# A change to a kernel

A Trainium2 kernel in raw Bass. Each change is traced through the code before it is run; then its result is given, and at the end why.

## The inputs

From the reference program:

~~~python
D_MODEL = 1024
BATCH = 1
SEQ = 1024
DEPTH = 1
DEC_BATCH = 8
DEC_SEQ = 1
PAST_LEN = 8192
PAGE_SIZE = 128
N_META = 16
RET_HEADS = 4
RET_HEAD_DIM = 128
RET_W = RET_HEADS * RET_HEAD_DIM
CONV_CH = D_MODEL - RET_W
CONV_WIDTH = 31
CHUNK = 128
ROPE_BASE = 10000.0
D_FF = ((8 * D_MODEL // 3 + 255) // 256) * 256
IN_COLS = 4 * RET_W + 2 * CONV_CH
EPS = 1e-6
kernel_name = "hymba_retnet_conformer_decode_step"
_drawn_inputs = setup_inputs
def setup_inputs(seed: int = 0) -> dict:
    key = jax.random.key(seed)
    ks = jax.random.split(key, 20)
    f32 = jnp.float32
    nrm = lambda k, shape, s: jax.random.normal(k, shape, f32) * s
    gain = lambda k: 1.0 + nrm(k, (DEPTH, D_MODEL), 0.05)
    return {
        "x_prompt": nrm(ks[0], (BATCH, SEQ, D_MODEL), 1.0),
        "x_sample": nrm(ks[1], (DEC_BATCH, DEC_SEQ, D_MODEL), 1.0),
        "state_ret": nrm(ks[2], (DEPTH, DEC_BATCH, RET_HEADS, RET_HEAD_DIM, RET_HEAD_DIM), 0.1),
        "state_conv": nrm(ks[3], (DEPTH, DEC_BATCH, CONV_WIDTH - 1, CONV_CH), 0.5),
        "meta_tokens": nrm(ks[4], (N_META, D_MODEL), 1.0),
        "norm_mix_pre": gain(ks[5]),
        "norm_mix_post": gain(ks[6]),
        "norm_ffn_pre": gain(ks[7]),
        "norm_ffn_post": gain(ks[8]),
        "w_in": nrm(ks[9], (DEPTH, D_MODEL, IN_COLS), D_MODEL ** -0.5),
        "conv_w": nrm(ks[10], (DEPTH, CONV_WIDTH, CONV_CH), CONV_WIDTH ** -0.5),
        "conv_b": nrm(ks[11], (DEPTH, CONV_CH), 0.02),
        "conv_ln_g": 1.0 + nrm(ks[12], (DEPTH, CONV_CH), 0.05),
        "conv_ln_b": nrm(ks[13], (DEPTH, CONV_CH), 0.02),
        "w_out": nrm(ks[14], (DEPTH, RET_W + CONV_CH, D_MODEL), (RET_W + CONV_CH) ** -0.5),
        "w_ffn_in": nrm(ks[15], (DEPTH, D_MODEL, 2 * D_FF), D_MODEL ** -0.5),
        "w_ffn_out": nrm(ks[16], (DEPTH, D_FF, D_MODEL), D_FF ** -0.5),
    }
def setup_inputs(seed=0):
    import zlib
    import numpy as np
    out = dict(_drawn_inputs(seed))
    spreads = {}
    factors = {'conv_ln_b': 4.899}
    for name, (base, spread) in spreads.items():
        noise = np.random.default_rng([zlib.crc32(name.encode()), seed]).standard_normal(out[name].shape)
        drawn = base * np.exp(spread * noise) if base else spread * noise
        out[name] = __import__('jax').numpy.asarray(drawn.astype(out[name].dtype))
    for name, factor in factors.items():
        out[name] = (out[name] * factor).astype(out[name].dtype)
    return out
~~~

## The kernel

This version passes the check below. Parts that the changes do not touch are left out, as marked.

~~~python
from contextlib import ExitStack
import concourse.bass as bass
from concourse import mybir
ALU = mybir.AluOpType
ACT = mybir.ActivationFunctionType
AX_X = mybir.AxisListType.X
F32 = mybir.dt.float32
F32R = mybir.dt.float32r
P = 128
D = 1024
SEQ = 1024
META = 16
NS = 8
H = 4
DH = 128
RW = H * DH
CC = D - RW
CT = CC // P
CW = 31
DFF = 2816
KT = D // P
EPS = 1e-6
PAST = 8192
ROPE_BASE = 10000.0
T_IN = META + SEQ + NS
T_OUT = SEQ + NS
TILES = SEQ // P
IN_CHUNKS = [(0, 350), (350, 350), (700, T_IN - 700)]
QG_CHUNKS = [(META, 350 - META)] + IN_CHUNKS[1:]
MIX_TILES = [(0, 2), (2, 4), (4, 6), (6, 8)]
MIX_WIDTHS = (2 * P + NS, 2 * P, 2 * P, 2 * P)
SAMPLES = len(MIX_TILES)
CONV_ORDER = (0, SAMPLES, 1, 2, 3)
UPAD = CW - 1
UCOLS = UPAD + T_IN
NG = DFF // (2 * P)
SLOTS = 4
FRAW = 3
HALF = T_OUT // 2
SUBW = (HALF - 2 * P, 2 * P)
TILE_ORDER = (0, 1, 8, 2, 3, 4, 5, 6, 7)
MIX_RING = 4
RING = 7
AHEAD = 6
MIX_AHEAD = 3
CATCH_UP = {7: (10, 11), 8: (12, 13), 9: (14, 15), 10: (16,), 11: (17,), 12: (18,), 13: (19,)}
QUAD = HALF // 2
DOWN_P = (0, 1, 3, 2, 4, 6, 5)
DOWN_QUADRANT = ((0, 0), (1, 0), (0, 1), (1, 1), (1, 1), (0, 0), (1, 0))
DOWN_ACT = (0, 2, 3, 1, 0, 1, 2)
ACT_COUNT = (1, 4, 3, 2, 5, 7, 6)
ACC_LAST = 28 * (NG - 1)
FIRST_JOBS = ((0, 0), (1, 0), (0, 1), (1, 1), (0, 2), (1, 2))
N_IN = 24
N_OUT = 8
TAPS = (CT - 1) * CW
OUT_TILES = [(i * P, P) for i in range(TILES)] + [(SEQ, NS)]
MIX_PRODUCTS = {8: (-7, -6, -5), 9: (-4, -3), 10: (-2, -1)}
OPERAND = (0, 4, 2, 3, 5, 1, 6)
LAST_ORDER = (5, 7, 3, 4, 6, 1, 8, 0, 2)
DOWN_ORDER = (2, 1, 0)
DOWN_CHUNKS = ((0, 2 * P), (2 * P, HALF - P), (HALF + P, HALF - P))
Y_STEPS = (9, 12, 15, 17, 19, 21, 23)
Y_PAIRS = (0, 1, 0, 1, 0, 1, 0, 2, 1)
GAIN_PAIRS = {7: 3, 8: 2}
LEADS = 2
X_LAST = (1, 8, 3, 5, 7)
MIX_PAIR = {0: 2, 1: 0, 8: 1, 2: 3, 3: 2, 4: 1, 5: 0, 6: 2, 7: 1}
C_DECEND, C_DECMETA, C_EPS = 128, 132, 136
N_TAB = 140
def gammas():
    return [1.0 - 2.0 ** (-5.0 - h) for h in range(H)]
def build(nc, x_prompt, x_sample, state_ret, state_conv, meta, n_mix_pre, n_mix_post, n_ffn_pre,
          n_ffn_post, w_in, conv_w, conv_b, ln_g, ln_b, w_out, w_ffn_in, w_ffn_out,
          tab, tab_mask, tab_rope,
          y_prompt, y_sample, ret_prompt, conv_prompt, ret_sample, conv_sample):
    ctx = ExitStack()
    with ctx:
        def at(name, shape, off, dt=F32):
            return nc.alloc_sbuf_tensor_at(name, shape, dt, offset=off)
        def sem(name):
            return ctx.enter_context(nc.semaphore(name))
        A = (nc.sbuf_base + 31) // 32 * 32
        half_in, half_out = KT * T_IN * 4, KT * T_OUT * 4
        B = A + 2 * half_in
        C = B + 2 * half_in
        CTAIL = C + SLOTS * 4096 + SLOTS * 8192
# ... lines 88 to 99 stand in the diff
               for part in range(2)] for i in range(2)]
        es_at = A + 4 * 4096 + 2 * x1_b
        e_s1 = at("e_s1", [P, HALF], es_at)
        e_s2 = at("e_s2", [P, HALF], es_at + row_b)
        e_s3 = at("e_s3", [P, HALF], mix_at[3] + x1_b)
        junk_e = at("junk_e", [P, 8, P], es_at)
        junk_a = at("junk_a", [P, 8, P], x1_at[0][0] + 20 * P * 4)
        junk_c = at("junk_c", [P, 8, P], x1_at[1][1] + 20 * P * 4)
# ... lines 108 to 114 stand in the diff
        gT = at("gT", [P, H, T_IN], B + 12 * tile_b)
        rope = at("rope", [P, 2, T_IN], B + 12 * tile_b)
        swp = at("swp", [P, 2, 350], B + 14 * tile_b)
        rc = at("rc", [P, 2, 350], B + 15 * tile_b)
        junk0 = at("junk0", [P, D], B + 15 * tile_b)
        w2_hi = at("w2_hi", [P, SLOTS, D], B + 4 * tile_b, F32R)
        w2_lo = at("w2_lo", [P, SLOTS, D], B + 4 * tile_b + SLOTS * 4096, F32R)
        f_first = at("f_first", [P, 2, D], B + 4 * tile_b + SLOTS * T_OUT * 4)
        t_first = at("t_first", [P, 3, D // 2], B + 4 * tile_b + SLOTS * T_OUT * 4 + 2 * 4096)
        ffn_acc = at("ffn_acc", [P, KT, T_OUT], B + 4 * tile_b)
        h = [at(f"h_ring{i}", [P, D], B + 4096 * i) for i in range(3)]
        x_a = at("x_a", [P, 8, P], B + 3 * 4096)
        act_hi = at("act_hi", [P, 4, HALF], B, F32R)
        act_lo = at("act_lo", [P, 4, HALF], B + 2 * T_OUT * 4, F32R)
        x0_at = B + 4 * tile_b + KT * T_OUT * 4
        x0_end = x0_at + 28 * SUBW[0] * 4
        x0_hi = at("x0_hi", [P, 28, SUBW[0]], x0_at, F32R)
        x0_junk = at("x0_junk", [P, 28, SUBW[0]], x0_at)
        h_sc = at("h_sc", [P, D], C + 3 * 4096)
        raw = at("raw", [P, SLOTS, D], C)
        state_sb = at("state_sb", [P, H, NS, DH], C)
        w_hi = at("w_hi", [P, SLOTS, D], C + SLOTS * 4096, F32R)
        w_lo = at("w_lo", [P, SLOTS, D], C + SLOTS * 4096 + SLOTS * 4096, F32R)
        wo_raw = at("wo_raw", [P, 3, D], C + SLOTS * 4096 + SLOTS * 4096)
        q_spread = at("q_spread", [P, H * NS, H * NS], C + SLOTS * 4096 + SLOTS * 4096 + 3 * 4096)
        f_raw = at("f_raw", [P, FRAW, D], A)
        f_sum = at("f_sum", [P, 2, D // 2], A + FRAW * 4096)
        x_diff_t = at("x_diff", [P, HALF], x0_end)
        x_side_t = at("x_side", [P, HALF], x0_end + row_b)
        e_sg = at("e_sg", [P, HALF], x0_end + 2 * row_b)
        x_diff, x_side = x_diff_t[:, :], x_side_t[:, :]
        x0_lo = at("x0_lo", [P, 28, SUBW[0]], CTAIL, F32R)
        x0_sum = at("x0_sum", [P, 28, SUBW[0]], CTAIL)
        keep = CTAIL + 28 * SUBW[0] * 4
        gain_mp = at("gain_mp", [P, D], keep)
        gain_fp = at("gain_fp", [P, D], keep + 4096)
        m_sc = at("m_sc", [P, D], keep + 8192)
        ring_at = [C + (8 + i) * 4096 for i in range(4)] + [keep + i * 4096 for i in range(3)]
        w_ring = [at(f"w_ring{i}", [P, 2, D // 2], o, F32R) for i, o in enumerate(ring_at)]
        fx_hi = [at(f"fx_hi{f}", [P, D], ring_at[2 * f], F32R) for f in range(2)]
        fx_lo = [at(f"fx_lo{f}", [P, D], ring_at[2 * f + 1], F32R) for f in range(2)]
        h_fin = [at(f"h_fin{t}", [P, D], CTAIL + 4096 * t if t < 5 else x0_at + 4096 * (t - 5)) for t in range(9)]
        g_last = at("g_last", [P, D], x0_at + 4 * 4096)
        g_diag = at("g_diag", [P, KT, P], x0_at + 6 * 4096)
        sq_last = at("sq_last", [P, D], x0_at + 5 * 4096)
        mask = at("mask", [P, H, P], CTAIL)
        R = at("R", [P, 2, H, DH], CTAIL + 2048)
        ST = at("ST", [P, 2, H, P], CTAIL + 6144)
        sqj = at("sqj", [P, H, DH], CTAIL + 10240)
        kcol = at("kcol", [P, H, NS], CTAIL + 12288)
        v_s = at("v_s", [NS, H, DH], CTAIL + 14336)
        gain_pre = at("gain_pre", [P, D], CTAIL + 2048)
        sconv = at("sconv", [4 * (CW - 1), 2, CC], CTAIL + 6144)
        sprod = at("sprod", [P, CT, NS, CW - 1], CTAIL + 10240)
        cwrows = at("cwrows", [CW + 3, CC], CTAIL + 14080)
        tapp = at("tapp", [P, 2, SEQ], CTAIL + 6144)
        u = at("u", [P, CT, UCOLS], DD)
        cacc = at("cacc", [P, 2, SEQ], DD + CT * UCOLS * 4)
        yn = at("yn", [P, 2, CC], DD + CT * UCOLS * 4)
        v_rows = at("v_rows", [P, 2, RW], DD + CT * UCOLS * 4 + SEQ * 4)
        small = DD + CT * UCOLS * 4 + 2 * SEQ * 4
        t_sm = at("t_sm", [P, N_TAB], small)
        cw = at("cw", [P, CT, CW + 3], small + 608)
        ys = at("ys", [P, CT, NS], small + 1152)
        ysc = at("ysc", [P, CT, NS], small + 1280)
        st = at("st", [P, 160], small + 1408)
        nhalf = at("nhalf", [P, H], small + 2048)
        y_smp = at("y_smp", [P, KT, NS], small + 1152)
        osT = at("osT", [P, H, NS], small + 2080)
        ost = at("ost", [H * NS, DH], small + 2208)
        smix = at("smix", [P, N_OUT, NS], small + 2208)
        ident = t_sm[:, 0:P]
        last_u = R[0:CW - 1, 1].rearrange("p a n -> p (a n)")
        new_u = sqj[0:NS, :, :].rearrange("p a n -> p (a n)")
        ps = ctx.enter_context(nc.psum_tensor("ps", [P, 8, 512], F32))
        ps2 = ps[:, :, :].rearrange("p (a b) n -> p a (b n)", b=2)
        tap_acc = ps2[:, 3, :]
        s_tab, s_tab2, s_x, s_misc, s_gpre = sem("tables_in"), sem("rotation_and_mask_in"), [sem(f"x_in{t}") for t in range(9)], sem("misc_in"), sem("gain_pre_then_gain_last_in")
        s_nh = sem("neg_half_set_then_u_pad_zeroed_then_gain_diagonal_built")
        s_ss, s_var, s_rstd, s_xs, s_xT, s_xhi, s_xlo = (sem(n) for n in (
# ... lines 195 to 229 left out
        s_xa, s_xs32, s_xs14, s_shi, s_slo = (sem(n) for n in (
# ... lines 231 to 245 left out
        h_scr = nc.dram_tensor("h_scratch", [T_OUT, D], F32, kind="Internal").ap()
# ... lines 247 to 251 left out
        def pairs_before(t):
            return 0 if t < 2 else 1 if t == TILES else t // 2 + 1
# ... lines 254 to 294 left out
        def side(first):
            return ffn_acc[:, 0, HALF:T_OUT] if first else x_side
        def gate_1(first):
            return ffn_acc[:, 1, HALF:T_OUT] if first else e_sg[:, :]
# ... lines 299 to 331 left out
        def x_block(t):
# ... lines 333 to 335 left out
            if t < TILES:
                i = t // 2 - 2
                return x1[i][0], x1[i][1], x1_f[i]
# ... lines 339 to 545 left out
        def _(pool):
# ... lines 547 to 591 left out
            def spread_q():
# ... lines 593 to 596 left out
                g.tensor_copy(diagonal.rearrange("p (a n) -> p a n", a=H),
                              qT[:, :, META + SEQ:T_IN]).then_inc(s_qsp, 1)
# ... lines 599 to 619 left out
            def x_sums_14(t):
# ... lines 621 to 623 left out
                pool.wait_ge(s_xs32, 2 * pairs_before(t) + 2)
                g.tensor_tensor(xs[:, 20:24], xs[:, 16:20], xa[:, 0:4], ALU.add).then_inc(s_xs14, 1)
                g.tensor_tensor(xs[:, 24:28], xa[:, 4:8], xs[:, 16:20], ALU.subtract).then_inc(s_xs14, 1)
# ... lines 627 to 772 left out
        def _(act):
# ... lines 774 to 786 left out
            def x_hi(t):
                act.wait_ge(s_xT, t + 1)
                src = ps2[:, x_pair(t), :].rearrange("p (k n) -> p k n", k=KT)
                if t == 0:
                    s.copy(xn_hi[:, :, 0:META], src[:, :, 0:META])
                    s.copy(xn_hi[:, :, META + SEQ:T_IN], src[:, :, META:META + NS]).then_inc(s_xhi, 1)
# ... lines 793 to 1016 left out
            def x_own(t):
# ... lines 1018 to 1020 left out
                p2 = 2 * pairs_before(t)
                act.wait_ge(s_hT, place(t) + 1)
                if t % 2 == 0:
                    if p2:
                        act.wait_ge(s_xs32, p2)
                        act.wait_ge(s_xs14, p2)
# ... lines 1027 to 1030 left out
            def x_sums_hi_32(t):
                xh, _, xs = x_block(t)
                act.wait_ge(s_xs32, 2 * pairs_before(t) + 2)
                s.copy(xh[:, 12:20], xs[:, 12:20]).then_inc(s_shi, 1)
            def x_sums_hi_14(t):
                xh, _, xs = x_block(t)
                act.wait_ge(s_xs14, 2 * pairs_before(t) + 2)
# ... lines 1038 to 1185 left out
        def _(dve):
# ... lines 1187 to 1202 left out
            def x_lo(t):
                dve.wait_ge(s_xhi, t + 1)
                src = ps2[:, x_pair(t), :].rearrange("p (k n) -> p k n", k=KT)
                if t == 0:
                    v.tensor_tensor(xn_lo[:, :, 0:META], src[:, :, 0:META],
                                    xn_hi[:, :, 0:META].bitcast(F32), ALU.subtract)
                    v.tensor_tensor(xn_lo[:, :, META + SEQ:T_IN], src[:, :, META:META + NS],
                                    xn_hi[:, :, META + SEQ:T_IN].bitcast(F32), ALU.subtract).then_inc(s_xlo, 1)
# ... lines 1211 to 1314 left out
            v.tensor_scalar(kcol[:, :, :], kT[:, :, META + SEQ:T_IN], float(DH) ** -0.5, None,
# ... lines 1316 to 1358 left out
            def os_gate():
                dve.wait_ge(s_osb, 1)
                v.tensor_tensor(osT[:, :, :], ps[:, 5, 2 * P:2 * P + H * NS].rearrange("p (a n) -> p a n", a=H),
                                gT[:, :, META + SEQ:T_IN], ALU.mult).then_inc(s_osg, 1)
# ... lines 1363 to 1407 left out
                                       in1=t_sm[:, C_EPS:C_EPS + H], op0=ALU.mult, op1=ALU.add).then_inc(s_ovar, 1)
                dve.wait_ge(s_kv, n + 2)
                dve.wait_ge(s_R, n + 1)
                if n == 0:
                    dve.wait_ge(s_cpout, 16)
                for hh in range(H):
                    ins = v.scalar_tensor_tensor(out=R[:, (n + 1) % 2, hh, :], in0=R[:, n % 2, hh, :],
                                                 scalar=gam[hh] ** P, in1=ps[:, 4, hh * DH:(hh + 1) * DH],
                                                 op0=ALU.mult, op1=ALU.add)
                ins.then_inc(s_R, 1)
                if n == 5:
                    w_split_lo(N_IN)
                    w_split_lo(N_IN + 1)
                if n == 7:
                    w_split_lo(N_IN + SLOTS)
                ln_stats(n + 1)
                dve.wait_ge(s_orstd, n + 1)
                c0 = META + n * P
                v.tensor_tensor(qT[:, :, c0:c0 + P], ps[:, o_bank(n), :].rearrange("p (a n) -> p a n", a=H),
                                st[:, 32:36].unsqueeze(2).to_broadcast([P, H, DH]), ALU.mult).then_inc(s_on, 1)
                ln_shift(n + 1)
                if n >= 1:
                    ret_out(n - 1)
                if 1 <= n < 5:
                    state_update(2 * n - 1)
                if n == 5:
                    os_var()
                if n >= 5:
                    ret_lo(n - 5)
            w_split_lo(N_IN + SLOTS + 1)
            ret_out(TILES - 1)
            w_split_lo(N_IN + SLOTS + 2)
            w_split_lo(N_IN + SLOTS + 3)
            ret_lo(3)
            dve.wait_ge(s_gains, 32)
            def mix_var(o):
                n = OUT_TILES[TILE_ORDER[o]][1]
                dve.wait_ge(s_mss, o + 1)
                v.tensor_scalar(st[0:n, 105 + o:106 + o], st[0:n, 96 + o:97 + o], 1.0 / D, EPS,
                                ALU.mult, ALU.add).then_inc(s_mvar, 1)
            def mix_scale(o):
                t = TILE_ORDER[o]
                n = OUT_TILES[t][1]
                dve.wait_ge(s_mr, o + 1)
                if o >= 1:
                    dve.wait_ge(s_h, o)
                v.scalar_tensor_tensor(out=m_sc[0:n, :], in0=ps2[0:n, mix_pair(t), :],
                                       scalar=st[0:n, 114 + o:115 + o], in1=gain_mp[0:n, :],
                                       op0=ALU.mult, op1=ALU.mult).then_inc(s_mg, 1)
            def h_var(o):
                n = OUT_TILES[TILE_ORDER[o]][1]
                dve.wait_ge(s_hss, o + 1)
                v.tensor_scalar(st[0:n, 132 + o:133 + o], st[0:n, 123 + o:124 + o], 1.0 / D, EPS,
                                ALU.mult, ALU.add).then_inc(s_hvar, 1)
            def h_scale(o):
                n = OUT_TILES[TILE_ORDER[o]][1]
                dve.wait_ge(s_hr, o + 1)
                if o >= 1:
                    dve.wait_ge(s_hT, o)
                v.scalar_tensor_tensor(out=h_sc[0:n, :], in0=h[o % 3][0:n, :],
                                       scalar=st[0:n, 141 + o:142 + o], in1=gain_fp[0:n, :],
                                       op0=ALU.mult, op1=ALU.mult).then_inc(s_hs, 1)
            def x_own_lo(t):
                xh, xl, xs = x_block(t)
                n = 4 if t == TILES else P
                src = ps2[:, 3, :].rearrange("p (k n) -> p k n", k=KT)
                p2 = 2 * pairs_before(t)
                if t % 2 == 0:
                    dve.wait_ge(s_fhi, p2 + (2 if t == TILES else 1))
                    v.tensor_tensor(xl[:, 0:8], x_rows(t, src), xh[:, 0:8].bitcast(F32), ALU.subtract).then_inc(s_flo, 1)
                if t % 2 or t == TILES:
                    low = x_rows(t, src, False)
                    dve.wait_ge(s_xa, pairs_before(t) + 1)
                    dve.wait_ge(s_hT, place(t) + 1)
                    v.tensor_tensor(xs[:, 12:16], x_a[:, 0:4, 0:n], low[:, 0:4],
                                    ALU.subtract).then_inc(s_xs32, 1)
                    dve.wait_ge(s_xs32, p2 + 1)
                    dve.wait_ge(s_fhi, p2 + 2)
                    v.tensor_tensor(xs[:, 16:20], low[:, 4:8], xs[:, 12:16], ALU.subtract).then_inc(s_xs32, 1)
                    v.tensor_tensor(xl[:, 8:12], low[:, 4:8], xh[:, 8:12].bitcast(F32), ALU.subtract).then_inc(s_flo, 1)
# ... lines 1488 to 1494 stand in the diff
                dve.wait_ge(s_ohi, hi_splits(g, k))
                v.tensor_tensor(w_slot(k, 1), w_op(k, first), w_slot(k, 0).bitcast(F32),
                                ALU.subtract).then_inc(s_olo, 1)
            def u2(g, e, first, k, last):
                for ss in subs_of(first, k):
                    c = sub_cols(ss)
                    dve.wait_ge(s_pd, products(g, k, ss, first))
                    dve.wait_ge(s_s1, 4 * g + 2 * e + ss + 1)
                    if e:
                        dve.wait_ge(s_alo, 7 * g + (2 if last else 1))
                        if not last:
                            dve.wait_ge(s_asum, 4 * g + 1)
                    elif not first:
                        dve.wait_ge(s_alo, 7 * g)
                    v.tensor_tensor(e_s2[:, c], ps[:, 4 + 2 * ss, 0:SUBW[ss]], e_s1[:, c], ALU.add).then_inc(s_s2, 1)
            def u3(g, e, first, k):
                for ss in subs_of(first, k):
                    c = sub_cols(ss)
                    dve.wait_ge(s_pd, products(g, k, ss, first))
                    v.tensor_tensor(e_s3[:, c], ps[:, 4 + 2 * ss, 0:SUBW[ss]], e_s1[:, c], ALU.add).then_inc(s_s3, 1)
                for ss in subs_of(first, k):
                    c = sub_cols(ss)
                    dve.wait_ge(s_s3, 4 * g + 2 * e + ss + 1)
                    v.tensor_tensor(e_s1[:, c], ps[:, 5 + 2 * ss, 0:SUBW[ss]], e_s3[:, c], ALU.add).then_inc(s_c21, 1)
            def act2(g, e, first, k, last):
                dst = e_s3 if e or last else side(first)
                for ss in subs_of(first, k):
                    c = sub_cols(ss)
                    dve.wait_ge(s_pd, products(g, k, ss, first))
                    v.tensor_tensor(e_s3[:, c], ps[:, 1 + 2 * ss, 0:SUBW[ss]], e_s3[:, c], ALU.add).then_inc(s_c22, 1)
                for ss in subs_of(first, k):
                    c = sub_cols(ss)
                    n = 4 * g + 2 * e + ss + 1
                    dve.wait_ge(s_sgb, n)
                    dve.wait_ge(s_c22, n)
                    v.tensor_tensor(dst[:, c], e_s3[:, c], e_s1[:, c], ALU.mult).then_inc(s_p2, 1)
            def up1(g, e, first, k):
                for ss in subs_of(first, k):
                    c = sub_cols(ss)
                    dve.wait_ge(s_pd, products(g, k, ss, first))
                    v.tensor_tensor(e_s2[:, c], ps[:, 1 + 2 * ss, 0:SUBW[ss]], e_s2[:, c], ALU.add).then_inc(s_c12, 1)
            def act1(g, e, first, k):
                up1(g, e, first, k)
                for ss in subs_of(first, k):
                    c = sub_cols(ss)
                    n = 4 * g + 2 * e + ss + 1
                    dve.wait_ge(s_sga, n)
                    dve.wait_ge(s_c12, n)
                    v.tensor_tensor(e_s2[:, c], e_s2[:, c], gate_1(first)[:, c], ALU.mult).then_inc(s_p1, 1)
            def down_w_lo(g, f):
                dve.wait_ge(s_ohi, hi_splits(g, 13) + f + 1)
                v.tensor_tensor(fx_lo[f][:, :], f_raw[:, 1 + f, :], fx_hi[f][:, :].bitcast(F32),
                                ALU.subtract).then_inc(s_olo, 1)
            def product_step(g, k, first, last=False):
                e, p = part_of(k)
                if k == 7 or k == 0 and first:
                    act1(g, 0, first, k - 1)
                for q in w_ops_at(k, first, last):
                    w_op_lo(g, q, first)
                if p == 1:
                    u2(g, e, first, k, last)
                if p == 3:
                    u3(g, e, first, k)
                if p == 4:
                    act2(g, e, first, k, last)
                if k in (10, 12) and last:
                    down_w_lo(g, (k - 10) // 2)
            mix_var(0)
            mix_var(1)
            mix_var(2)
            mix_scale(0)
            mix_scale(1)
            h_var(0)
            h_scale(0)
            mix_scale(2)
            h_var(1)
            mix_var(3)
            h_var(2)
            mix_scale(3)
            h_var(3)
# ... lines 1575 to 1699 left out
        def _(pe):
# ... lines 1701 to 1788 left out
            for hh in range(H):
                tr(ps[0:META, 0, hh * DH:(hh + 1) * DH], vT[:, hh, 0:META], ident)
                tr(ps[0:META, 1, hh * DH:(hh + 1) * DH], kT[:, hh, 0:META], ident)
                tr(ps[0:NS, 2, hh * DH:(hh + 1) * DH], vT[:, hh, META + SEQ:T_IN], ident)
# ... lines 1793 to 1971 left out
            def h_back(t):
# ... lines 1973 to 1977 left out
                else:
                    pe.wait_ge(s_flo, o if o < 3 else o + 1)
                    pe.wait_ge(s_xs32, 2 * pairs_before(t))
# ... lines 1981 to 2178 left out
~~~

## The check

Each version is built for the chip and then run in the instruction-level simulator with its race detector on. The run must end, and the outputs must be finite and agree with the reference within bounds. A version can fail by a data race, a semaphore race, a deadlock, NaN or inf, wrong values, a read of memory that it has not written, or a refusal by the build. The simulator fills memory that was never written with NaN and refuses most reads of bytes that still belong to an earlier tile.

## Change 1, to the kernel above

~~~diff
--- before.py
+++ after.py
@@ -88,12 +88,14 @@
         DD = CTAIL + SLOTS * 4096
         xn_hi = at("xn_hi", [P, KT, T_IN], A, F32R)
         xn_lo = at("xn_lo", [P, KT, T_IN], A + half_in, F32R)
+        tile_b = T_IN * 4
         mix_at = [A + 2 * KT * 4 * sum(MIX_WIDTHS[:i]) for i in range(4)]
         mix = [at(f"mix{i}", [P, 2, KT, n], mix_at[i], F32R) for i, n in enumerate(MIX_WIDTHS)]
         x1_b = 28 * P * 4
         row_b = HALF * 4 + 16
         x1_at = ((A + 4 * 4096, mix_at[3]), (A + 4 * 4096 + x1_b, C + 4 * 4096 + 1696))
-        x1_f = [at(f"x1_f{i}", [P, 28, P], x1_at[1][i]) for i in range(2)]
+        x1_f = [at("x1_f0", [P, 28, P], x1_at[1][0]),
+                at("x1_f1", [P, 28, P], B + 4 * tile_b + 2 * T_OUT * 4 - 12 * P * 4)]
         x1_gap = [(b - a) // 4 for a, b in x1_at]
         x1_both = [at(f"x1_both{part}", [P, x1_gap[part] + 28 * P], x1_at[part][0], F32R) for part in range(2)]
         x1 = [[x1_both[part][:, i * x1_gap[part]:i * x1_gap[part] + 28 * P].rearrange("p (q n) -> p q n", q=28)
@@ -108,7 +110,6 @@
         o_last = at("o_last", [P, 9, D], A)
         x_st = at("x_st", [P, 9, D], B)
         xs_st = at("xs_st", [P, 3, D], B + 9 * 4096)
-        tile_b = T_IN * 4
         qT = at("qT", [P, H, T_IN], B)
         kT = at("kT", [P, H, T_IN], B + 4 * tile_b)
         vT = at("vT", [P, H, T_IN], B + 8 * tile_b)
@@ -1488,7 +1489,8 @@
             def x_sums_lo(t, i):
                 xh, xl, xs = x_block(t)
                 q = slice(20, 28) if i else slice(12, 20)
-                dve.wait_ge(s_xs14, 2 * pairs_before(t) + 2)
+                if i or t != 7:
+                    dve.wait_ge(s_xs14, 2 * pairs_before(t) + 2)
                 dve.wait_ge(s_shi, 2 * pairs_before(t) + i + 1)
                 v.tensor_tensor(xl[:, q], xs[:, q], xh[:, q].bitcast(F32), ALU.subtract).then_inc(s_slo, 1)
             def w_op_lo(g, k, first=False):
~~~

### Trace

1. The diff, hunk by hunk.
   - Hunk 1: `tile_b` is defined earlier. `x1_f[1]` leaves `x1_at[1][1]` for `B + 4 * tile_b + 2 * T_OUT * 4 - 12 * P * 4`; `x1_f[0]` keeps its place.
   - Hunk 2: the old `tile_b` line goes.
   - Hunk 3: `x_sums_lo` skips the `s_xs14` wait when `i == 0` and `t == 7`. The `s_shi` wait and the `s_slo` increment stay.

2. Is the earlier name sound? `tile_b = T_IN * 4` = 1048*4 = 4192 needs constants only, and `B` is set above it. The later uses get the same value.

3. Bytes of the new tensor, relative to F = B + 16768. `T_OUT * 4` = 4128, so row 12 starts at F+8256 and row 28 ends at F+8256+8192 = F+16448. The printed accesses to `xs` touch rows 12:28 only: `xs[:, 12:16]`, `16:20`, `20:24`, `24:28`. The span lies in `ffn_acc` rows 2 and 3 (F+8256 to F+16512). `side(first)` and `gate_1(first)` use rows 0 and 1, which end at F+8256. `f_first` starts at F+16512, and `t_first` follows it. Nothing of these overlaps. The region is inside already allocated bytes, so there is no space growth.

4. Do the bytes still serve as `w2_hi`/`w2_lo`? `w2_hi` is F to F+16384 and `w2_lo` starts at F+16384, so slots 2 and 3 and 64 bytes of `w2_lo` are shared. They hold later output-projection weights, apparently for the mix products. The first write of `xs` for block i=1 is in `x_own_lo(7)`, because the `if t % 2` branch excludes t=6. It waits `s_hT` at place(7)+1 = 9; tile 7 is last in `TILE_ORDER`. The transposes of h for tile 7 depend on tile 7's mix result. The Trainium skill's TensorE page says matmuls complete in program order, so earlier mix products have read their weights by then.

5. Who writes each `xs` row before it is read? DVE writes 12:16, waits `s_xs32 >= p2+1`, then writes 16:20 and increments again. Pool waits `s_xs32 >= p2+2` and writes 20:24 and 24:28 under the same `x_block` name. ACT waits `p2+2` before copying 12:20, and `s_xs14 >= p2+2` for the second half. With t=7, `pairs_before` = 4, so p2 = 8 and the counts are 9 and 10. All rows are written under the new address.

6. Why did the removed wait exist? Formerly `xs` and `xl` for i=1 were the same bytes, so `xl[:, 12:20]` overwrote `xs[16:20]`, which Pool reads in both `s_xs14` instructions. Now `xl` remains at C+18080 while row 12 of `xs` is at F+8256. The low write no longer touches Pool's input. For t=5 the alias stays through `x1_f[0]`, and the condition keeps the wait there; t=1, 3 and 8 keep it too.

7. Does `x_sums_lo(7, 0)` still order its inputs? It needs `xh[12:20]` and `xs[12:20]`. `s_shi >= 9` counts ACT's copy for i=0, and that copy began after `s_xs32 >= 10`. Both DVE writes are thus complete before the subtract. No different increment meets this threshold, since the earlier four pairs give eight.

8. Can the destination `xl[12:20]` meet an older reader or writer? It lies in the `w_hi` area, C+24224 to C+28320. The same DVE queue already waited `s_hT >= 9`, so mix products there are finished. `junk_c` covers rows 20:28 only, outside this write.

9. What did the lost wait protect transitively? Pool may still be reading `x_a` (B+12288) and `xs[16:20]` when DVE moves on. `x_sums_lo(7, 1)` still waits `s_xs14 >= 10`. The DVE scratch `e_s1` to `e_s3` lies in A, away from both. `act_lo` overlaps `x_a`, but full activations follow products that need the `20:28` sums.

10. Can an early down result land in `ffn_acc` rows 2 or 3 while `xs` is live? The down product follows group 0's products, whose second sub-block needs `x1` tile 7, hence `s_slo`. The exact PE order and the remaining `first` scratch helpers are left out, so this closes only as far as the printed dependencies show.

11. Could a stall arise? A wait was removed and no increment was; each count stays reachable.

12. The riskiest new access is Pool's and DVE's writing of `xs` rows over `w2` weights, closed by `dve.wait_ge(s_hT, place(t) + 1)`. The removed wait is matched exactly to the separated buffer. The forecast is a pass, with left-out scratch users of `ffn_acc` rows 2 and 3 as the remaining doubt.

Verdict before the run: it passes the check (chance of passing: 85 in 100).

### Result

The version passed the check. It also gave the right result on a Trainium2 chip.

## Why change 1 passed

A near version failed with a data race:

~~~text
RaceCondition: Single-core race (core 0)
WRITE(x0_lo_101) without proper synchronization with prior op READ(x0_sum_102) which is Pool instruction #145, but this WRITE is only synchronized with Pool instructions through #142.
Prior Instruction I-802 :  PL TensorTensor out=[dt.float32@x0_sum_102_set+6496:[[7280, 128], [260, 4], [1, 4]]] in=[dt.float32@x_a_84_set+512:[[1024, 128], [128, 4], [1, 4]], dt.float32@x0_sum_102_set+4416:[[7280, 128], [260, 4], [1, 4]]] op=AluOpType.subtract  update:S[x_sums_1_4]++1
[cut]
~~~

From that version to this one:

~~~diff
--- before.py
+++ after.py
@@ -1490,5 +1490,5 @@
                 xh, xl, xs = x_block(t)
                 q = slice(20, 28) if i else slice(12, 20)
-                if i or t < 7:
+                if i or t != 7:
                     dve.wait_ge(s_xs14, 2 * pairs_before(t) + 2)
                 dve.wait_ge(s_shi, 2 * pairs_before(t) + i + 1)
~~~

The wait could be dropped where the low-part write no longer lands on bytes that Pool reads. `x_sums_lo(t, 0)` writes `xl[:, 12:20]`, while Pool's `g.tensor_tensor(xs[:, 24:28], xa[:, 4:8], xs[:, 16:20], ALU.subtract)` reads `xs[:, 16:20]`. For t=7 the change moves `x1_f1` to bytes in the B region that `xl` does not share, whereas `xl` stays at C+18080. The write therefore misses Pool's input, and `s_shi` still orders ACT's copy.

The other blocks still alias. `x0_lo` and `x0_sum` both start at CTAIL, and `x1_f0` sits at `x1_at[1][0]`. The line that keeps the wait for them is `if i or t != 7:`.

The near version had `if i or t < 7:`, which also skips the wait for t=8, the sample tile. The message fits that tile: the Pool read of `x0_sum` starts at 4416 = 16*260 + 256, four columns wide, and the output at 6496 = 24*260 + 256. That is the subtract into rows 24:28. The write to `x0_lo` was synchronized only through Pool #142, while the read was #145. The writing instruction is not printed; it is likely the subtract of `x_sums_lo(8, 0)`. The deciding rule, shown by code and message, is that a write over aliased bytes must wait for the other engine's last read.

The trace in hindsight. Step 6 decided it: it found that the removed wait guarded `xs[16:20]` against the low write into the same bytes, that this holds no longer for t=7, and that t=1, 3, 5 and 8 keep the wait. The near version's race bears this out for t=8. Recounting confirms F+8256 to F+16448, C+24224 to C+28320, and the thresholds 9 and 10. Steps 4, 7, 9 and 10 rested partly on left-out lines, namely the mix products, the second `s_shi` copy and the down-product order. The pass settles the doubt about scratch users of `ffn_acc` rows 2 and 3 for the simulator's race detector; the right chip result adds one correct run.

To carry over. When separating two aliased buffers lets a wait be dropped, list every block the shared helper serves and check that the new condition skips the wait only for the block that was separated, including the odd last tile.
